# A change to a kernel

A Trainium2 kernel in raw Bass for eight cores. Each change is traced through the code before it is run; then its result is given, and at the end why.

## The inputs

From the reference program:

~~~python
D_MODEL = 1024
BATCH = 1
SEQ = 1024
DEPTH = 2
CHUNK = 64
HEAD_DIM = 64
A_HEADS = 8
A_LEFT_CHUNKS = 8
A_MAX_REL = 256
B_Q_HEADS = 8
B_KV_HEADS = 2
B_GROUP = B_Q_HEADS // B_KV_HEADS
B_WINDOW = 128
B_LEFT_CHUNKS = B_WINDOW // CHUNK - 1
ROPE_THETA = 10000.0
RMS_EPS = 1e-6
WIDTH_A = A_HEADS * HEAD_DIM
WIDTH_B = B_Q_HEADS * HEAD_DIM
KV_WIDTH_B = B_KV_HEADS * HEAD_DIM
SPLITS = (WIDTH_A, WIDTH_A, WIDTH_A, WIDTH_A, WIDTH_B, KV_WIDTH_B, KV_WIDTH_B, WIDTH_B, D_MODEL, D_MODEL)
D_IN = sum(SPLITS)
kernel_name = "hybrid_chunked_relbias_swa_sink_gated_merge"
_drawn_inputs = setup_inputs
def setup_inputs(seed: int = 0) -> dict:
    key = jax.random.key(seed)
    ks = jax.random.split(key, 10)
    x = jax.random.normal(ks[0], (BATCH, SEQ, D_MODEL), jnp.float32)
    offsets = jax.random.randint(ks[1], (BATCH,), 0, 100000, dtype=jnp.int32)
    positions = offsets[:, None] + jnp.arange(SEQ, dtype=jnp.int32)[None, :]
    norm_g = 1.0 + 0.05 * jax.random.normal(ks[2], (DEPTH, D_MODEL), jnp.float32)
    w_in = jax.random.normal(ks[3], (DEPTH, D_MODEL, D_IN), jnp.float32) * D_MODEL ** -0.5
    rel_bias = 0.5 * jax.random.normal(ks[4], (DEPTH, A_HEADS, 2 * A_MAX_REL + 1), jnp.float32)
    sinks = 0.5 * jax.random.normal(ks[5], (DEPTH, B_Q_HEADS), jnp.float32)
    w_a_out = jax.random.normal(ks[6], (DEPTH, WIDTH_A, D_MODEL), jnp.float32) * WIDTH_A ** -0.5
    w_b_out = jax.random.normal(ks[7], (DEPTH, WIDTH_B, D_MODEL), jnp.float32) * WIDTH_B ** -0.5
    w_out = jax.random.normal(ks[8], (DEPTH, D_MODEL, D_MODEL), jnp.float32) * D_MODEL ** -0.5
    final_g = 1.0 + 0.05 * jax.random.normal(ks[9], (D_MODEL,), jnp.float32)
    return {"x": x, "positions": positions, "norm_g": norm_g, "w_in": w_in,
            "rel_bias": rel_bias, "sinks": sinks, "w_a_out": w_a_out,
            "w_b_out": w_b_out, "w_out": w_out, "final_g": final_g}
def setup_inputs(seed=0):
    import zlib
    import numpy as np
    out = dict(_drawn_inputs(seed))
    spreads = {}
    factors = {'norm_g': 6.359, 'sinks': 8.0}
    for name, (base, spread) in spreads.items():
        noise = np.random.default_rng([zlib.crc32(name.encode()), seed]).standard_normal(out[name].shape)
        drawn = base * np.exp(spread * noise) if base else spread * noise
        out[name] = __import__('jax').numpy.asarray(drawn.astype(out[name].dtype))
    for name, factor in factors.items():
        out[name] = (out[name] * factor).astype(out[name].dtype)
    return out
~~~

## The kernel

This version passes the check below. Parts that the changes do not touch are left out, as marked.

~~~python
from collections import namedtuple
from contextlib import ExitStack
import concourse.bass as bass
import numpy as np
from concourse import mybir
F32 = mybir.dt.float32
F32R = mybir.dt.float32r
I32 = mybir.dt.int32
ACT = mybir.ActivationFunctionType
ALU = mybir.AluOpType
CORES = 8
P = 128
# ... lines 13 to 16 left out
HD = 64
# ... lines 18 to 20 left out
WIDTH = HEADS * HD
KV_HEADS = 2
KVW = KV_HEADS * HD
HALF = HD // 2
ROPE_THETA = 10000.0
EPS = 1e-6
SCALE = HD ** -0.5
# ... lines 28 to 38 left out
NA = 3
# ... lines 40 to 42 left out
ROOTS = [(0, [3], 1), (0, [4], 2), (0, [5], 3), (0, [6, 7], 5), (0, [0, 1, 2], 8),
# ... lines 44 to 53 left out
def plan_units():
    units = []
    for l in range(DEPTH):
        i = 0
        for which in "AB":
            for p in range(HP):
                for u in (range(2) if which == "A" else [None]):
                    for m in QT[l]:
                        keys = list(range(max(0, m - LEFT[which]), m + 1))
                        units.append(Unit(len(units), i, l, which, p, u, m, keys))
                        i += 1
    return units
UNITS = plan_units()
OF_LAYER = [[t for t in UNITS if t.l == l] for l in range(DEPTH)]
# ... lines 68 to 90 left out
    if n < 18:
        return n % 4
    if n < NW:
        return (2, 3, 4, 5, 0, 1)[(n - 18) % 6]
    if n < OUT1:
        return (n - NW) % SLOTS
    return SLOTS + n - OUT1 if n < OUT1 + 4 else n - OUT1 - 2
FORMER, held = {}, {}
for n in range(2 * NW):
    FORMER[n] = held.get(slot(n))
    held[slot(n)] = n
Piece = namedtuple("Piece", "n l kind a b blocks tiles")
PIECES, PN = [], {}
def add_piece(l, kind, a, b, blocks, tiles):
    PN[l, kind, a, b] = len(PIECES)
    PIECES.append(Piece(len(PIECES), l, kind, a, b, [W[(l, *x)] for x in blocks], tiles))
    return len(PIECES) - 1
def v_pieces(l, half, tiles):
    return [add_piece(l, "V", half, t, [("vA", 2 * half), ("vA", 2 * half + 1)], [t]) for t in tiles]
def k_pieces(l, p, parts=None):
    return [add_piece(l, "K", p, i, [("kA", p)], [None]) for i in parts or range(3 if l == 0 else 2)]
def q_pieces(p):
    return [add_piece(0, "Q", p, i, [("qA", p)], [None]) for i in range(2)]
def kv_pieces(l):
    return [add_piece(l, "KV", 0, a, [("kB", 0), ("vB", 0)], [a, a + 1]) for a in KBT[l][::2]]
def qb_pieces(l, half):
    tiles = ([3, 4], [5, 6], [7]) if l == 0 else ([7],)
    return [add_piece(l, "QB", half, i, [("qB", 2 * half), ("qB", 2 * half + 1)], ts) for i, ts in enumerate(tiles)]
def z_pieces(l):
    if l == 0:
        return [add_piece(0, "Z", b, i, [("zA", b) if b < 4 else ("zB", b - 4)], [None]) for b in range(8) for i in range(2)]
    return [add_piece(1, "Z2", f, 0, [("zA", 2 * f), ("zA", 2 * f + 1)] if f < 2 else
                      [("zB", 2 * f - 4), ("zB", 2 * f - 3)], [7]) for f in range(4)]
FILL = [{}, {}]
def spread(l, pieces, first, last):
    chunks = [(n, c) for n in pieces for c in range(KC * len(PIECES[n].tiles))]
    steps = last - first + 1
    for s in range(steps):
        some = chunks[len(chunks) * s // steps:len(chunks) * (s + 1) // steps]
        for n in sorted({n for n, _ in some}):
            of = [c for m, c in some if m == n]
            FILL[l].setdefault(first + s, []).append((n, of[0], of[-1] + 1))
# ... lines 133 to 143 stand in the diff
V_FIRST[1] = [n for t in HT[1] for half in range(2) for n in v_pieces(1, half, [t])]
QA = [add_piece(1, "QA", half, 0, [("qA", 2 * half), ("qA", 2 * half + 1)], [7]) for half in range(2)]
spread(1, QA, -2, -2)
spread(1, k_pieces(1, 0), -1, -1)
spread(1, k_pieces(1, 1), 0, 0)
spread(1, kv_pieces(1), 1, 1)
spread(1, qb_pieces(1, 0), 2, 2)
spread(1, k_pieces(1, 2), 2, 2)
spread(1, k_pieces(1, 3), 3, 3)
spread(1, qb_pieces(1, 1), 4, 4)
Z2 = z_pieces(1)
G2 = [add_piece(1, "G2", br, c, [("gAgB"[2 * br:2 * br + 2], 2 * c), ("gAgB"[2 * br:2 * br + 2], 2 * c + 1)], [7])
      for br in range(2) for c in range(4)]
for i, n in enumerate(Z2 + G2):
    spread(1, [n], 5 + i, 5 + i)
STAGED = ("KV", "QB", "QA", "Z2")
STEP0 = (-2, -2)
LAG_T, LAG_V, LAG_Y = 2, 3, 4
STEPS = [len(OF_LAYER[0]) + LAG_Y, len(OF_LAYER[1]) + LAG_Y + 2]
ENDS = {}
for l in range(DEPTH):
    for s, some in FILL[l].items():
        for n, _, c in some:
            if c == KC * len(PIECES[n].tiles):
                ENDS[n] = s
OUT_AT, latest = {}, [-99, -99]
for x in PIECES:
    if x.n in ENDS:
        latest[x.l] = OUT_AT[x.n] = max(latest[x.l], ENDS[x.n] + (x.kind in STAGED))
def rank(kinds):
    no, out = 0, {}
    for x in PIECES:
        if x.kind in kinds:
            no += 1
            out[x.n] = no
    return out
OUT_NO = rank(("V", "K", "Q", "KV", "QB", "QA", "Z"))
STAGE_NO, ROPE_NO = rank(STAGED), rank(("KV", "QB"))
KV_NO, G2_NO, Z2_NO = rank(("KV",)), rank(("G2",)), rank(("Z2",))
def staged_at(l, s):
    return [x.n for x in PIECES if x.l == l and x.kind in STAGED and ENDS.get(x.n) == s]
def out_at(l, s):
# ... lines 186 to 216 left out
for n in range(LOADS1, OUT1):
    LOAD_AT[1].setdefault(max(release_step(n), -1), []).append(n)
LOAD_AT[1][12] += range(OUT1, OUT1 + 4)
BIAS_BUFS = 3
BRANCH_ORDER = ((0, 0), (1, 0), (0, 1), (1, 1), (2, 0), (2, 1), (3, 0), (3, 1))
O_UNITS = ([(c, t) for c in range(4) for t in ([3, 4, 5], [6, 7])], [(c, [7]) for c in range(4)])
def last_unit(l, b):
    which, p = "AB"[b // HP], b % HP
    return [t for t in OF_LAYER[l] if t.which == which and t.p == p][-1].i
GATE_AT = [{}, {}]
for l in range(DEPTH):
    for b in range(2 * HP):
        z = OUT_AT[PN[0, "Z", b, 1]] if l == 0 else OUT_AT[PN[1, "Z2", b // 2, 0]]
        GATE_AT[l].setdefault(max(z + 1, last_unit(l, b) + LAG_Y), []).append(b)
def build(nc, x, positions, norm_g, weights, rel_bias, sinks, final_g, rope_freq, pad, out):
    ctx = ExitStack()
    with ctx:
        base = (nc.sbuf_base + 1023) // 1024 * 1024 - 512
        def at(name, shape, dt, kb):
            return nc.alloc_sbuf_tensor_at(name, shape, dt, offset=base + int(kb * 1024))
        def sem(name):
            return ctx.enter_context(nc.semaphore(name))
        def wait(eng, s, value):
            if value > 0:
                eng.wait_ge(s, value)
        hTb = [at(f"hTb{i}", [P, KC, NB], F32R, 20 * i) for i in range(2)]
        hTa = [at(f"hTa{i}", [P, KC, NA * P], F32R, 40 + 12 * i) for i in range(2)]
        h_f = [at(f"h_f{i}", [P, KC, NB], F32, 20 * i) for i in range(2)]
        w_hi = at("w_hi", [P, SLOTS, KC, P], F32R, 64)
        w_lo = at("w_lo", [P, SLOTS, KC, P], F32R, 112)
        w_raw = at("w_raw", [P, SLOTS, KC, P], F32, 112)
        wx_hi = at("wx_hi", [P, 4, KC, P], F32R, 40)
        wx_lo = at("wx_lo", [P, 4, KC, P], F32R, 156)
        wx_raw = at("wx_raw", [P, 4, KC, P], F32, 156)
        xt = at("xt", [P, ST, D], F32, 156)
        xr = at("xr", [P, NB // P, D], F32, 136)
        xs7 = at("xs7", [P, D], F32, 108)
        junk = [at("junk0", [P, 2, D], F32, 128), at("junk1", [P, 2, 256], F32, 60), at("junk2", [P, 2, 256], F32, 102)]
        table = at("table", [DEPTH * HEADS, TW], F32, 136)
        ext = at("ext", [DEPTH * HEADS, EXT], F32, 141)
        norm_row = [at("norm_row0", [P, D], F32, 96), at("norm_row1", [P, D], F32, 182)]
        k_st = [[[at(f"k0{q}{u}", [P, SEQ], F32R, (128, 160)[q] + 4 * u) for u in range(2)] for q in range(2)],
                [[at(f"k1{q}{u}", [P, NB], F32R, 40 + 5 * q + 2.5 * u) for u in range(2)] for q in range(HP)]]
# ... lines 260 to 266 stand in the diff
        vb_st = [at("vb0", [P, 6, KV_HEADS, 3, HD], F32R, 52), at("vb1", [P, 2, KV_HEADS, 3, HD], F32R, 183.5)]
        pt = [at(f"pt{i}", [P, 5, 2, P], F32R, 102 + 5 * i) for i in range(2)]
        ptb = [at(f"ptb{i}", [P, 2, 2, 2, P], F32R, 102 + 5 * i) for i in range(2)]
        s_buf = [[at(f"s0{i}", [P, SW], F32, 146 + 2.5 * i) for i in range(4)],
                 [at(f"s1{i}", [P, SW], F32, 176 + 2.5 * i) for i in range(3)]]
        bias = [at(f"bias{i}", [P, SW], F32, 188 + 2.5 * i) for i in range(BIAS_BUFS)]
        rc = [at("rc0", [P, 512], F32, 156), at("rc1", [P, 256], F32, 100)]
        rs = [at("rs0", [P, 512], F32, 158), at("rs1", [P, 256], F32, 186.5)]
        ya = at("ya", [P, HP, NB], F32, 178)
        yb = at("yb", [P, HP, NB], F32, 88)
        z_act = [at(f"z_act{i}", [P, NB], F32, 170 + 2.5 * i) for i in range(2)]
        yg = [[at("yg_hi", [P, KC, NB], F32R, 136), at("yg_lo", [P, KC, NB], F32R, 156)],
              [hTb[0][:, :, 2 * P:3 * P], hTb[1][:, :, 0:P]]]
        mg = [[at("mg0_hi", [P, KC, NB], F32R, 40), at("mg0_lo", [P, KC, NB], F32R, 88)],
              [at("mg1_hi", [P, KC, P], F32R, 144), at("mg1_lo", [P, KC, P], F32R, 148)]]
        gate = [at(f"gate{i}", [P, NB], F32, 188 + 2.5 * i) for i in range(2)]
        merged = [at("merged0", [P, NB], F32, 193), at("merged1", [P, NB], F32, 60)]
        y1, z_row, merged_row = [h_f[0][:, :, i * P:i * P + P] for i in (0, 1, 3)]
        gate_row = [h_f[1][:, :, i * P:i * P + P] for i in (1, 2)]
        g_row = at("g_row", [P, D], F32, 60)
        y_fin = at("y_fin", [P, D], F32, 188)
        corner = at("corner", [P, 2, CHUNK], F32, 195.5)
        pad_bc = at("pad_bc", [P, SEQ], F32R, 196)
        pad_f = at("pad_f", [P, SEQ], F32, 196)
        mask_b = at("mask_b", [P, 6, P], F32, 200)
        cos_t = at("cos_t", [P, ST, HALF], F32, 203)
        sin_t = at("sin_t", [P, ST, HALF], F32, 204)
        ident = at("ident", [P, P], F32, 205)
        ones = at("ones", [P, P], F32R, 205.5)
        small = at("small", [P, 320], F32, 206)
        nsink = small[:, 16:32]
        part_sq = small[:, 32:128].rearrange("p (l m c) -> p l m c", l=3, c=4)
        ssq, rms, rstd, rsq = [small[:, 128 + 24 * i:152 + 24 * i].rearrange("p (l m) -> p l m", l=3)
                               for i in range(4)]
        nmax, esum, rinv = [small[:, 224 + 16 * i:240 + 16 * i].rearrange("p (i u) -> p i u", u=2) for i in range(3)]
        warm = small[:, 272:274]
        pos_i = at("pos_i", [P, ST], I32, 207.25)
        pos_f = at("pos_f", [P, ST], F32, 207.28125)
        freq = at("freq", [P, HALF], F32, 207.3125)
        ang = at("ang", [P, 2, ST * HALF], F32, 96)
        turns = at("turns", [P, ST * HALF], F32, 98)
        turns_i = at("turns_i", [P, ST * HALF], I32, 99)
        wrap = at("wrap", [P, ST * HALF], F32, 100)
        acc = ctx.enter_context(nc.psum_tensor("acc", [P, 8, 512], F32))
        ext_dram = nc.dram_tensor("ext_dram", [DEPTH * HEADS, EXT + 1], F32, kind="Internal").ap()
        bias_dram = nc.dram_tensor("bias_dram", [DEPTH * HEADS, P, SW], F32, kind="Internal").ap()
        def flat(i):
            return acc[:, 2 * i:2 * i + 2, :].rearrange("p b c -> p (b c)")
        x_in = [sem(f"x_in{m}") for m in range(ST)]
        x_res = [sem(f"x_res{m}") for m in range(ST)]
        w_in = [sem(f"w_in{i}") for i in range(SLOTS + 4)]
        bias_in = [sem(f"bias_in{i}") for i in range(BIAS_BUFS)]
        bias_out = [sem(f"bias_out{i}") for i in range(3)]
        (table_in, rope_in, sinks_in, norm_in, pad_in, gain_in, out_s, ext_ready, ext_out, ident_s, tab, tab_act, no_sq,
# ... lines 321 to 361 left out
            if kind in ("gA", "gB"):
                return g_done, 2 * b + (kind == "gB") + 1
            if kind == "ab":
                return yo_done, 2 * b + 2 if l == 0 else 2 * KC + BRANCH_ORDER.index((b // 2, 1)) + 1
            return o_done, max(f for f, u in enumerate(O_UNITS[0]) if u[0] == b // 2) + 1
        def x_tile(l, t):
            return xt[:, (t - NA) % ST, :] if l == 0 else xr[:, t - NA, :]
        def h_rows(t):
            if t < NA:
                return [h[:, :, t * P:t * P + P] for h in hTa]
            return [h[:, :, (t - NA) * P:(t - NA + 1) * P] for h in hTb]
        def h_cols(half):
            return [h[:, :, 320 * half:320 * half + 320] for h in hTb]
        def halves(ap):
            return ap.rearrange("p (n c) -> p n c", n=2)
        def bank(n):
            return acc[:, 5 + n % 3, :]
        def turned(n):
            return bank(n).rearrange("p (b s) -> p b s", b=2)
        def rows_of(u):
            return slice(u * HD, u * HD + HD)
        def s_of(t):
            return s_buf[t.l][t.i % len(s_buf[t.l])]
        def s_pair(t):
            return s_of(t)[:, 0:528].rearrange("p (u c) -> p u c", u=2)
        def scores_psum(t):
            if t.which == "A":
                return flat(0)[:, P:P + len(t.keys) * P]
            return acc[:, t.i % 2, :].rearrange("p (u c) -> p u c", u=2)
        def head(t):
            return t.l * HEADS + 2 * t.p + t.u
        def tr_bank(g):
            return acc[:, 2 + g % 2, :]
        def y_place(t, u):
            cols = slice((t.m - QT[t.l][0]) * P, (t.m - QT[t.l][0] + 1) * P)
            if t.l == 1:
                return y1[rows_of(u), t.p + (HP if t.which == "B" else 0), :]
            return (ya if t.which == "A" else yb)[rows_of(u), t.p, cols]
        def y_block(l, b):
            if l == 1:
                return y1[:, b, :]
            return ya[:, b, :] if b < HP else yb[:, b - HP, :]
# ... lines 404 to 410 stand in the diff
            if x.l == 1:
                return slice(320 * x.b, 320 * x.b + 320)
            return slice(0, NA * P) if x.b == 0 else slice(NA * P + 320 * (x.b - 1), NA * P + 320 * x.b)
        def k_moving(x):
            return [h[:, :, :] for h in hTa] if x.l == 0 and x.b == 0 else h_cols(x.b - (x.l == 0))
        def k_buffer(x):
            return k_st[x.l][x.a % 2 if x.l == 0 else x.a]
        def branch_psum(c, br):
            return acc[:, ((0, 1), (2, 5))[br][c % 2], 0:256]
        def merge_psum(c):
            return acc[:, 3 + c % 2, 0:256]
        def o_psum(l, f):
            return flat(f % 4) if l == 0 else acc[:, (6, 7, 0, 1)[f], :]
        GA, BA, GB, BB = [acc[:, 2 * i:2 * i + 2, 0:320] for i in (0, 1, 3, 2)]
        BIAS_HEADS = DEPTH * HEADS
        A_UNITS = [t for t in UNITS if t.which == "A"]
        def last_of_head(h):
            return [t for t in A_UNITS if head(t) == h][-1]
        def first_of_head(h):
            return [t for t in A_UNITS if head(t) == h][0]
        def last_of_pair(l, which, p):
            return [t for t in UNITS if (t.l, t.which, t.p) == (l, which, p)][-1]
        block = ctx.enter_context(nc.Block())
        @block.sync
        def _(sp):
            x_v = x.rearrange("(m p) c -> p m c", p=P)
            def load(n):
                if FORMER[n] is not None:
                    sp.wait_ge(*used(FORMER[n]))
                elif n >= OUT1:
                    sp.wait_ge(av_done, OF_LAYER[1][FIRST_B[1]].g)
                elif n >= NW:
                    sp.wait_ge(o_done, len(O_UNITS[0]))
                    sp.wait_ge(ht_ps, HT0[1] + 2)
                elif n >= 18:
                    sp.wait_ge(av_done, OF_LAYER[0][FIRST_B[0]].g)
                raw, _, _ = w_parts(n)
                sp.dma_start(raw, weights[n // NW, block_id(n)]).then_inc(w_in[slot(n)], 16)
            def load_x(l, t):
                sp.dma_start(x_tile(l, t), x_v[:, t, :]).then_inc((x_in, x_res)[l][t], 16)
            def load_bias(h):
                sp.wait_ge(bias_out[0 if h < BIAS_BUFS else 1 if h < HEADS else 2], 16)
# ... lines 453 to 513 left out
            for half in range(2):
                sp.wait_ge(fin_y, half + 1)
                cols = slice(half * D // 2, (half + 1) * D // 2)
# ... lines 517 to 519 left out
        def _(pool):
# ... lines 521 to 591 left out
            def steps(l):
                units = OF_LAYER[l]
                for s in range(STEP0[l], STEPS[l]):
                    for t in units[FIRST_B[l]:]:
# ... lines 596 to 600 left out
                    if 0 <= s < len(units):
                        probs(units[s])
# ... lines 603 to 619 left out
        def _(pe):
# ... lines 621 to 647 left out
            def piece(n, first, end):
# ... lines 649 to 653 left out
                for c in range(first, end):
                    j, k = divmod(c, KC)
                    if x.tiles[0] is None:
# ... lines 657 to 659 left out
                    else:
                        t = x.tiles[j]
# ... lines 662 to 665 left out
                if end == KC * len(x.tiles):
                    mm.then_inc(pj_done, 1)
            def turn(n):
                x = PIECES[n]
                pe.wait_ge(rope_o, STAGE_NO[n])
                wide = P if x.kind == "KV" else 2 * P
                for cb in range(wide // P):
                    for j in range(len(x.tiles)):
                        mm = pe.transpose(turned(n)[:, cb, j * P:j * P + P],
                                          rc[x.l][:, j * wide + cb * P:j * wide + cb * P + P], ident[:, :])
                mm.then_inc(rt_ps, 1)
            def qk(t):
# ... lines 678 to 682 left out
                if t.which == "A":
# ... lines 684 to 687 left out
                    if t.l == 0:
                        q = q_st[0][t.p % 2][t.u][:, :, (t.m - NA) * P:(t.m - NA + 1) * P]
# ... lines 690 to 703 left out
                if t.m == QT[t.l][0] and t.p % 2 == 0:
                    half = t.p // 2
                    last = PN[t.l, "QB", half, 2 if t.l == 0 else 0]
                    pe.wait_ge(pj_out, max(OUT_NO[last], OUT_NO[PN[t.l, "KV", 0, 6]]))
                wait(pe, mx_done, t.g if t.i == FIRST_B[t.l] else t.g - 1)
                kv, k0 = t.p // 2, (t.keys[0] - KBT[t.l][0]) * P
                rows = slice((t.m - QT[t.l][0]) * P, (t.m - QT[t.l][0] + 1) * P)
                for u in range(2):
                    q = qb_st[t.l][t.p // 2][:, 2 * (t.p % 2) + u, rows]
                    for part in range(2):
                        mm = pe.matmul(scores_psum(t)[:, u, :], q, kb_st[t.l][:, kv, part, k0:k0 + 2 * P],
                                       start=part == 0, stop=part == 1)
                mm.then_inc(qk_done, 1)
            def tr(t):
                pe.wait_ge(pr_done, t.g + 1)
                for i, (first, k) in enumerate(parts_of(t)):
                    g = GROUP0[t.g] + i
                    wait(pe, pl_done, g - 1)
                    if t.which == "A":
                        for j in range(k):
                            a = (first + j) * P
                            mm = pe.transpose(tr_bank(g)[:, j * P:j * P + P], s_of(t)[:, a:a + P], ident[:, :])
                    else:
                        for j in range(2):
                            for u in range(2):
                                mm = pe.transpose(tr_bank(g)[:, (2 * j + u) * P:(2 * j + u + 1) * P],
                                                  s_pair(t)[:, u, j * P:j * P + P], ident[:, :])
                    mm.then_inc(tr_done, 1)
            def av(t):
                pe.wait_ge(pl_done, GROUP0[t.g + 1])
                wait(pe, y_done, t.g)
                if t.which == "A":
                    pe.wait_ge(pj_out, max(OUT_NO[v_piece(t, m)] for m in t.keys))
                    for j, m in enumerate(t.keys):
                        v = v_tile(t.l, t.p // 2, m)[:, t.p % 2, 2 * t.u:2 * t.u + 2, :].rearrange("p i c -> p (i c)")
                        mm = pe.matmul(acc[:, 4, 0:256], v, pt[t.g % 2][:, j, :, :], start=j == 0,
                                       stop=j == len(t.keys) - 1)
                else:
                    for u in range(2):
                        for j, m in enumerate(t.keys):
                            v = vb_st[t.l][:, m - KBT[t.l][0], t.p // 2, 1 - u:3 - u, :].rearrange("p i c -> p (i c)")
                            mm = pe.matmul(acc[:, 4, 256 * u:256 * u + 256], v, ptb[t.g % 2][:, j, :, u, :],
                                           start=j == 0, stop=j == 1)
                mm.then_inc(av_done, 1)
            def steps(l):
                units = OF_LAYER[l]
# ... lines 750 to 759 stand in the diff
                        av(units[s - LAG_V])
            def gates_and_branches():
                pe.wait_ge(mx_done, END[0])
                pe.wait_ge(pl_done, GROUP0[END[0]])
                pe.wait_ge(pj_out, max(v for n, v in OUT_NO.items() if PIECES[n].l == 0))
                for i in range(KC):
                    for br, name in enumerate(("gA", "gB")):
                        n = W[0, name, i]
                        pe.wait_ge(*split_done(n))
                        wait(pe, sig_done, 2 * (i - 1) + br + 1)
                        for h in range(2):
                            mov = h_cols(h)
                            for k in range(KC):
                                mm = mm3((GA, GB)[br][:, h, :], w_one(n, k), [v[:, k, :] for v in mov], k == 0, k == KC - 1)
                        mm.then_inc(g_done, 1)
                    n = W[0, "ab", i]
                    pe.wait_ge(*split_done(n))
                    if i == 0:
                        pe.wait_ge(y_done, END[0])
                        pe.wait_ge(yg_l, 2 * HP)
                    for br in range(2):
                        wait(pe, mm_done, 3 * (i - 1) + br + 1)
                        for h in range(2):
                            for k in range(4):
                                mov = [v[:, 4 * br + k, 320 * h:320 * h + 320] for v in yg[0]]
                                mm = mm3((BA, BB)[br][:, h, :], w_one(n, 4 * br + k), mov, k == 0, k == 3)
                        mm.then_inc(yo_done, 1)
            def out_products():
                for f, (c, tiles) in enumerate(O_UNITS[0]):
                    n = W[0, "out", 2 * c]
                    pe.wait_ge(*split_done(n))
                    pe.wait_ge(*split_done(n + 1))
                    if f < 4:
                        pe.wait_ge(*((sig_done, 2 * 7 + 1) if f == 0 else (mm_done, 3 * 7 + (1 if f == 1 else 2))))
                    else:
                        pe.wait_ge(x_new, f - 3)
                    for j, t in enumerate(tiles):
                        rows = slice((t - NA) * P, (t - NA + 1) * P)
                        for k in range(KC):
                            if f == 0 and j == 0:
                                pe.wait_ge(mg_l, k + 1)
                            mm = mm3(o_psum(0, f)[:, 256 * j:256 * j + 256], [v[:, k, rows] for v in mg[0]], w_pair(n, k),
# ... lines 802 to 817 left out
            for i in range(len(HT[1])):
                for half in range(2):
                    piece(V_FIRST[1][2 * i + half], 0, KC)
# ... lines 821 to 848 left out
                pe.wait_ge(*split_done(n + 1))
                pe.wait_ge(yg_l, 2 * HP + 4 * br + 4)
                if c >= 2:
                    pe.wait_ge(mm_done, 3 * (KC + c - 2) + br + 1)
                for k in range(4):
                    mm = mm3(branch_psum(c, br), [v[:, 4 * br + k, :] for v in yg[1]], w_pair(n, 4 * br + k), k == 0, k == 3)
                mm.then_inc(yo_done, 1)
                if br == 1 and c >= 2:
                    merge_transposes(c - 2)
            merge_transposes(2)
            out_row(0, range(4))
            merge_transposes(3)
            out_row(0, range(4, KC)).then_inc(o_done, 1)
            for f in range(1, 4):
                out_row(f, range(KC)).then_inc(o_done, 1)
        @block.scalar
        def _(act):
            copy = ACT.Copy
            n_squares = [0]
            def squares(l, t, c0, cols, part):
                wait(act, sq_done, n_squares[0] - 1)
                n_squares[0] += 1
                act.activation(junk[l][:, n_squares[0] % 2, 0:cols], x_tile(min(l, 1), t)[:, c0:c0 + cols], ACT.Square,
                               accum_out=part_sq[:, l, t, part:part + 1]).then_inc(sq_done, 1)
            def root(i):
                l, tiles, _ = ROOTS[i]
                at_ = slice(tiles[0], tiles[-1] + 1)
                act.wait_ge(ms_done, i + 1)
                act.activation(rms[:, l, at_], ssq[:, l, at_], ACT.Sqrt).then_inc(rt_done, 1)
            def split_hi(n):
                if hi_engine(n) == "act":
                    raw, hi, _ = w_parts(n)
                    act.wait_ge(*landed(n))
                    act.activation(hi, raw, copy).then_inc(hi_act, 1)
            def h_hi(l, i):
                t, no = HT[l][i], HT0[l] + i
                act.wait_ge(ht_ps, no + 1)
                act.activation(h_rows(t)[0], flat(i % 2).rearrange("p (k s) -> p k s", k=KC), copy).then_inc(ht_hi, 1)
            def evac_hi(n):
                x, ps = PIECES[n], bank(n)
                if x.kind in STAGED:
                    act.wait_ge(rt_ps, STAGE_NO[n])
# ... lines 891 to 897 stand in the diff
                    src = ps[:, 0:256].rearrange("p (j u c) -> p j u c", j=2, u=2)
                    ins = act.activation(v_tile(x.l, x.a, x.tiles[0])[:, :, 0:4:3, :], src, copy)
                elif x.kind == "K":
                    if x.l == 0 and x.a >= 2:
                        act.wait_ge(qk_done, last_of_pair(0, "A", x.a - 2).g + 1)
                    cols = k_cols(x)
                    for u in range(2):
                        ins = act.activation(k_buffer(x)[u][rows_of(u), cols], ps[rows_of(u), 0:cols.stop - cols.start], copy)
                elif x.kind == "Q":
                    if x.a == 0:
                        act.wait_ge(ext_out, 16)
                    cols = slice(320 * x.b, 320 * x.b + 320)
                    for u in range(2):
                        q = q_st[0][x.a % 2][u]
                        act.activation(q[rows_of(u), 0, cols], ps[rows_of(u), 0:320], copy)
                        ins = act.activation(q[rows_of(1 - u), 1, cols], ps[rows_of(u), 0:320], copy)
                elif x.kind == "KV":
                    w = len(x.tiles) * P
                    cols = slice((x.tiles[0] - KBT[x.l][0]) * P, (x.tiles[0] - KBT[x.l][0]) * P + w)
                    for u in range(2):
                        src = ps[rows_of(u), 0:w]
                        act.activation(kb_st[x.l][rows_of(u), u, u, cols], src, copy)
                        ins = act.activation(kb_st[x.l][rows_of(1 - u), u, 1 - u, cols], src, copy)
                elif x.kind == "QB":
                    if x.l == 0:
                        act.wait_ge(qk_done, last_of_pair(0, "A", 2 + x.a).g + 1)
                    w = len(x.tiles) * P
                    c0 = (x.tiles[0] - QT[x.l][0]) * P
                    for u in range(2):
                        ins = act.activation(qb_st[x.l][x.a][rows_of(u), u:4:2, c0:c0 + w], turned(n)[rows_of(u), :, 0:w], copy)
                elif x.kind == "QA":
                    for u in range(2):
                        h, src = slice(4 * x.a + u, 4 * x.a + 4, 2), turned(n)[rows_of(u), :, 0:P]
                        act.activation(q1_st[rows_of(u), h, 0, :], src, copy)
                        ins = act.activation(q1_st[rows_of(1 - u), h, 1, :], src, copy)
                else:
                    b, half = x.a, x.b
                    if b < 2:
                        act.wait_ge(qk_done, OF_LAYER[0][FIRST_B[0]].g)
                    else:
                        act.wait_ge(zy_done, b - 1)
                    ins = act.activation(z_act[b % 2][:, 320 * half:320 * half + 320], ps[:, 0:320], ACT.Tanh, scale=0.5)
# ... lines 940 to 949 left out
            def staged_hi(n):
                x = PIECES[n]
                if x.kind == "KV":
                    act.wait_ge(rope_m, 2 * ROPE_NO[n])
                    t0 = x.tiles[0] - KBT[x.l][0]
                    src = bank(n).rearrange("p (m i c) -> p m i c", m=2, c=HD)[:, :, 2:4, :]
                    act.activation(vb_st[x.l][:, t0:t0 + 2, :, 1, :], src, copy).then_inc(vb_hi, 1)
                elif x.kind == "Z2":
                    act.wait_ge(pj_done, n + 1)
                    act.wait_ge(rt_ps, STAGE_NO[n] - 1)
                    act.activation(rc[1][:, :], bank(n)[:, 0:256], ACT.Tanh, scale=0.5).then_inc(z2_tanh, 1)
# ... lines 961 to 991 left out
            def steps(l):
                units = OF_LAYER[l]
                for s in range(STEP0[l], STEPS[l]):
                    if 0 <= s < len(units):
                        exps(units[s])
                    for n in out_at(l, s):
                        {"Z2": z2_out_of, "G2": g2_out_of}.get(PIECES[n].kind, evac_hi)(n)
                    for n in staged_at(l, s):
                        staged_hi(n)
                    if 0 <= s - LAG_T < len(units):
                        p_hi(units[s - LAG_T])
                    if 0 <= s - LAG_V < len(units):
                        y_out(units[s - LAG_V])
# ... lines 1005 to 1046 left out
            for f, (c, tiles) in enumerate(O_UNITS[0]):
                act.wait_ge(x_new, f + 1)
                for t in tiles:
# ... lines 1050 to 1087 left out
        def _(dve):
# ... lines 1089 to 1127 left out
            def inverse_root(i):
                l, tiles, sq = ROOTS[i]
                at_ = slice(tiles[0], tiles[-1] + 1)
# ... lines 1131 to 1159 left out
            def evac_lo(n):
                x, ps = PIECES[n], bank(n)
                dve.wait_ge(pj_hi, OUT_NO[n])
                if x.kind == "V":
                    v = v_tile(x.l, x.a, x.tiles[0])
# ... lines 1165 to 1179 left out
                elif x.kind == "KV":
                    w = len(x.tiles) * P
                    cols = slice((x.tiles[0] - KBT[x.l][0]) * P, (x.tiles[0] - KBT[x.l][0]) * P + w)
# ... lines 1183 to 1186 left out
                elif x.kind == "QB":
                    w = len(x.tiles) * P
                    c0 = (x.tiles[0] - QT[x.l][0]) * P
# ... lines 1190 to 1203 left out
            def rope(n):
                x = PIECES[n]
                nt, wide, t0 = len(x.tiles), 4 if x.kind == "KV" else 8, x.tiles[0]
# ... lines 1207 to 1209 left out
                both = [v[x.l][:, 0:nt * wide * HALF] for v in (rc, rs)]
# ... lines 1211 to 1214 left out
                if x.kind == "KV":
                    dve.wait_ge(vb_hi, KV_NO[n])
                    v = vb_st[x.l][:, t0 - KBT[x.l][0]:t0 - KBT[x.l][0] + 2]
                    src = bank(n).rearrange("p (m i c) -> p m i c", m=2, c=HD)[:, :, 2:4, :]
# ... lines 1219 to 1224 left out
            def staged(n):
# ... lines 1226 to 1228 left out
                elif x.kind == "QA":
                    dve.wait_ge(pj_done, n + 1)
                    dve.wait_ge(rt_ps, STAGE_NO[n] - 1)
                    dve.tensor_copy(rc[1][:, :], bank(n)[:, 0:256]).then_inc(rope_o, 1)
                else:
                    dve.wait_ge(z2_tanh, Z2_NO[n])
                    dve.scalar_tensor_tensor(out=rc[1][:, :], in0=rc[1][:, :], scalar=1.0, in1=bank(n)[:, 0:256],
                                             op0=ALU.add, op1=ALU.mult).then_inc(rope_o, 1)
            def maxes(t):
# ... lines 1238 to 1248 left out
                mi = t.m - NA
# ... lines 1250 to 1254 left out
                                                   ALU.add, ALU.min, nmax[:, i, u:u + 1])
                ins.then_inc(mx_done, 1)
            def recips(t):
                i = t.g % 8
                heads = slice(0, 1 if t.which == "A" else 2)
                dve.wait_ge(ex_done, t.g + 1)
                dve.reciprocal(rinv[:, i, heads], esum[:, i, heads]).then_inc(ri_done, 1)
            def p_lo(t):
                for i, (first, k) in enumerate(parts_of(t)):
                    g = GROUP0[t.g] + i
                    dve.wait_ge(ph_done, g + 1)
                    if t.which == "A":
                        hi, lo = [pt[t.g % 2][:, first:first + k, part, :] for part in range(2)]
                        src = tr_bank(g)[:, 0:k * P].rearrange("p (n c) -> p n c", c=P)
                    else:
                        hi, lo = [ptb[t.g % 2][:, :, part, :, :] for part in range(2)]
                        src = tr_bank(g).rearrange("p (j u c) -> p j u c", j=2, u=2)
                    dve.tensor_tensor(lo, src, hi.bitcast(F32), ALU.subtract).then_inc(pl_done, 1)
            def y_add(t, part):
                if part == 0:
                    dve.wait_ge(y_half, t.g + 1)
                else:
                    dve.wait_ge(y_mid, t.g + 1)
                for u in [t.u] if t.which == "A" else range(2):
                    c0 = (0 if t.which == "A" else 256 * u) + P * part
                    y = y_place(t, u)
                    ins = dve.tensor_tensor(y, acc[rows_of(u), 4, c0:c0 + P], y, ALU.add)
                ins.then_inc((y_mid, y_done)[part], 1)
            def gating(l, b):
                which, p = "AB"[b // HP], b % HP
                if l == 0:
                    dve.wait_ge(pj_out, OUT_NO[PN[0, "Z", b, 1]])
                else:
                    dve.wait_ge(z2_out, b // 2 + 1)
                dve.wait_ge(y_done, last_of_pair(l, which, p).g + 1)
                y = y_block(l, b)
                dve.tensor_tensor(y, y, z_act[b % 2][:, :] if l == 0 else z_row[:, b, :], ALU.mult).then_inc(zy_done, 1)
            def gated_lo(l, b):
                hi, lo = [v[:, b, :] for v in yg[l]]
                dve.wait_ge(yg_h, 2 * HP * l + b + 1)
                dve.scalar_tensor_tensor(out=lo, in0=y_block(l, b), scalar=0.5 if l == 0 else 1.0, in1=hi.bitcast(F32),
                                         op0=ALU.mult, op1=ALU.subtract).then_inc(yg_l, 1)
# ... lines 1297 to 1311 stand in the diff
                    for n in staged_at(l, s):
                        staged(n)
                    if 0 <= s - LAG_T < len(units):
                        p_lo(units[s - LAG_T])
                    for b in GATE_AT[l].get(s, ()):
                        gating(l, b)
                    if l == 0 and 0 <= s < TAB_STEPS:
                        wait(dve, tab, s)
                        angle_step(s)
                    for n in SPLIT_AT[l].get(s, ()):
                        split_lo(n)
                    if l == 1:
                        for b in GATE_AT[1].get(s - 2, ()):
                            gated_lo(1, b)
            inverse_root(0)
            dve.wait_ge(norm_in, 16)
            over_rms(0, 0)
            split_lo(1)
            h_lo(0, 0)
            for i in (1, 2):
                inverse_root(i)
                over_rms(0, i)
            bias_rows()
            h_lo(0, 1)
            evac_lo(V_FIRST[0][0])
            inverse_root(3)
            over_rms(0, 3)
            for i in range(2, len(HT[0])):
                h_lo(0, i)
                if i == 3:
                    inverse_root(4)
                evac_lo(V_FIRST[0][i - 1])
                if i + 2 < len(HT[0]):
                    over_rms(0, i + 2)
            evac_lo(V_FIRST[0][-1])
            dve.wait_ge(sinks_in, 16)
            dve.tensor_scalar(nsink, nsink, -1.0, None, ALU.mult)
            steps(0)
            dve.wait_ge(zy_done, 2 * HP)
            for b in range(2 * HP):
                gated_lo(0, b)
            for i in range(KC):
# ... lines 1354 to 1366 left out
            def residual(f):
                c, tiles = O_UNITS[0][f]
                if f < 2:
                    for t in tiles:
                        dve.wait_ge(x_res[t], 16)
                dve.wait_ge(o_done, f + 1)
                a = tiles[0] - NA
                xv = xr[:, a:a + len(tiles), 256 * c:256 * c + 256]
                dve.tensor_tensor(xv, o_psum(0, f)[:, 0:256 * len(tiles)].rearrange("p (m c) -> p m c", c=256), xv,
# ... lines 1376 to 1388 left out
            for i in range(len(HT[1])):
                if i == 1:
                    over_rms(1, 4)
                for half in range(2):
                    evac_lo(V_FIRST[1][2 * i + half])
                    if (i, half) in ((2, 1), (3, 1)):
                        split_lo(NW + 2 * i + half)
# ... lines 1396 to 1434 left out
            for half in range(2):
                cols = slice(half * D // 2, (half + 1) * D // 2)
# ... lines 1437 to 1467 left out
~~~

## The check

Each version is built for the chip and then run in the instruction-level simulator with its race detector on. The run must end, and the outputs must be finite and agree with the reference within bounds. A version can fail by a data race, a semaphore race, a deadlock, NaN or inf, wrong values, a read of memory that it has not written, or a refusal by the build. The simulator fills memory that was never written with NaN and refuses most reads of bytes that still belong to an earlier tile.

## Change 1, to the kernel above

~~~diff
--- before.py
+++ after.py
@@ -133,11 +133,11 @@
 V_FIRST = [v_pieces(0, 0, HT[0]), None]
 spread(0, k_pieces(0, 0), -2, -2)
 spread(0, q_pieces(0), -1, -1)
-spread(0, k_pieces(0, 1) + q_pieces(1), 0, 9)
-spread(0, k_pieces(0, 2) + q_pieces(2), 10, 19)
-spread(0, v_pieces(0, 1, [0, 1, 2]), 20, 22)
-spread(0, v_pieces(0, 1, [3, 4]), 23, 23)
-spread(0, v_pieces(0, 1, [5, 6]) + k_pieces(0, 3, [0]) + v_pieces(0, 1, [7]) + k_pieces(0, 3, [1, 2]) + q_pieces(3), 24, 29)
+spread(0, k_pieces(0, 1) + q_pieces(1), 0, 8)
+spread(0, k_pieces(0, 2) + q_pieces(2), 10, 18)
+spread(0, v_pieces(0, 1, [0, 1, 2, 3]), 20, 22)
+spread(0, v_pieces(0, 1, [4, 5]) + k_pieces(0, 3, [0]) + v_pieces(0, 1, [6]) + k_pieces(0, 3, [1]) + v_pieces(0, 1, [7]) +
+       k_pieces(0, 3, [2]) + q_pieces(3), 23, 28)
 spread(0, kv_pieces(0) + qb_pieces(0, 0), 30, 37)
 spread(0, qb_pieces(0, 1), 40, 44)
 spread(0, z_pieces(0), 45, 61)
@@ -260,7 +260,7 @@
         q_st = [[[at(f"q0{q}{u}", [P, 2, NB], F32R, (136, 168)[q] + 5 * u) for u in range(2)] for q in range(2)]]
         q1_st = at("q1_st", [P, HEADS, 2, P], F32R, 144)
         v_st = [at("v_st0", [P, ST, 2, 4, HD], F32R, 80), at("v_st1", [P, NB // P, HP, 4, HD], F32R, 156)]
-        v_late = at("v_late", [P, NA, 2, 4, HD], F32R, 96)
+        v_late = [at(f"v_late{i}", [P, 2, 4, HD], F32R, (96, 98, 100, 61)[i]) for i in range(NA + 1)]
         qb_st = [[at(f"qb0{i}", [P, 4, NB], F32R, (136, 160)[i]) for i in range(2)],
                  [at(f"qb1{i}", [P, 4, P], F32R, 60 + 2 * i) for i in range(2)]]
         kb_st = [at("kb0", [P, KV_HEADS, 2, 6 * P], F32R, 40), at("kb1", [P, KV_HEADS, 2, 2 * P], F32R, 96)]
@@ -404,7 +404,7 @@
         def v_tile(l, half, t):
             if l == 1:
                 return v_st[1][:, t - NA, 2 * half:2 * half + 2]
-            return v_late[:, t] if half == 1 and t < NA else v_st[0][:, t]
+            return v_late[t] if half == 1 and t <= NA else v_st[0][:, t]
         def v_piece(t, m):
             return PN[t.l, "V", t.p // 2, m]
         def k_cols(x):
@@ -750,10 +750,14 @@
                 for s in range(STEP0[l], STEPS[l]):
                     if 0 <= s < len(units):
                         qk(units[s])
-                    for n in staged_at(l, s - 1):
-                        turn(n)
+                    if l == 1:
+                        for n in staged_at(l, s - 1):
+                            turn(n)
                     for n, first, end in FILL[l].get(s, ()):
                         piece(n, first, end)
+                    if l == 0:
+                        for n in staged_at(l, s - 1):
+                            turn(n)
                     if 0 <= s - LAG_T < len(units):
                         tr(units[s - LAG_T])
                     if 0 <= s - LAG_V < len(units):
@@ -891,7 +895,7 @@
                 else:
                     act.wait_ge(pj_done, n + 1)
                 if x.kind == "V":
-                    if x.l == 0 and x.a == 1 and x.tiles[0] < NA:
+                    if x.l == 0 and x.a == 1 and x.tiles[0] <= NA:
                         act.wait_ge(tab_act, 2)
                     elif x.l == 0 and x.a == 1:
                         act.wait_ge(av_done, last_of_pair(0, "A", 1).g + 1)
@@ -1297,15 +1301,12 @@
             def steps(l):
                 units = OF_LAYER[l]
                 for s in range(STEP0[l], STEPS[l]):
+                    if 0 <= s - LAG_Y < len(units):
+                        y_add(units[s - LAG_Y], 0)
+                        y_add(units[s - LAG_Y], 1)
                     if 0 <= s < len(units):
                         maxes(units[s])
-                    old = 0 <= s - LAG_Y < len(units)
-                    if old:
-                        y_add(units[s - LAG_Y], 0)
-                    if 0 <= s < len(units):
                         recips(units[s])
-                    if old:
-                        y_add(units[s - LAG_Y], 1)
                     for n in out_at(l, s):
                         if n in OUT_NO:
                             evac_lo(n)
~~~

### Trace

1. Hunk by hunk.
 - Fills of layer 0: K1/Q1 in 0..8, K2/Q2 in 10..18, V half 1 tiles 0..3 in 20..22, then V4, V5, K(3,0), V6, K(3,1), V7, K(3,2), Q3 in 23..28. This touches piece numbers, the banks 5+n%3, `ENDS` and `OUT_AT`.
 - `v_late`: one tensor of three tiles at 96 becomes four tensors at 96, 98, 100 and 61.
 - `v_tile`: tile 3 of half 1 now lives in `v_late[3]` instead of `v_st[0][:, 3]`.
 - PE `steps`: in layer 0 `turn` comes after the pieces (`rt_ps`, `rope_o`).
 - ACT `evac_hi`: tile 3 waits on `tab_act` 2 instead of `av_done`.
 - DVE `steps`: both parts of `y_add` precede `maxes` and `recips` (`y_half`, `y_mid`, `y_done`, `mx_done`, `ri_done`).

2. Unit numbers of layer 0. The tile-7 output with 5 query tiles (3..7) gives 10 A units per pair: pair 0 is 0..9, pair 1 is 10..19, pair 2 is 20..29, pair 3 is 30..39; B starts at 40. K1/Q1 end by step 8 and are used at 10, and K2/Q2 end by 18 and are used at 20. `K` with `x.a` = 2 waits for the last QK of pair 0. Its first piece ends after step 10, when unit 9 has been issued. This closes.

3. Spread of the V pieces. Four pieces of 8 chunks make 32 chunks over 3 steps: 0..9 in step 20, 10..20 in 21, 21..31 in 22. V3 ends in step 22. The next spread has 9 pieces of 8, that is 72 chunks over 6 steps, 12 a step. V4 and half of V5 fall in step 23; the rest of V5 and all of K(3,0) in 24; V6 ends in 25, V7 in 26, Q3 in 28.
 Does AV get its V in time? Unit 20 (m=3) has its AV at step 23 and needs V0..V3, out at 22. Unit 21 (m=4) at 24 needs V4, out at 23. Unit 22 at 25 needs V5, out at 24. Unit 23 at 26 needs V6, out at 25. Unit 24 at 27 needs V7, out at 26. No cycle here.
 V4 still waits `av_done, last_of_pair(0, "A", 1).g + 1` = 20. AV of unit 19 is issued at step 22, before step 23. This closes too.

4. Why tile 3 was moved: V3 ends at step 22 in the pieces, ahead of AV(19) in that step, and pair 1 still reads `v_st[0][:, 3]`. A separate buffer removes that conflict. The question is whether the new bytes are free.

5. Bytes of `v_late[3]`: [P, 2, 4, 64] F32R is 2*4*64*4 = 2048 bytes, at 61..63 KB. Neighbours printed: `vb0` at 52 is 6*2*3*64*4 = 9216 bytes, 52..61, so it ends where the new tile starts. `kb0` is 40..52, `mg0_hi` 40..60, `w_hi` starts at 64. `g_row`, `junk1` and `qb1*` at 60 and 62 belong to layer 1 or later, and `merged1` at 60 to layer 0's gates and branches, after its steps.
 `hTa[1]` is `at(..., [P, KC, NA * P], F32R, 40 + 12 * i)`: 8*384*4 = 12288 bytes, 52..64. So it covers 61..63. The offset inside it is 9216..11264 bytes; one k row is 1536 bytes, so k=6 (9216..10752) lies wholly inside, and the first 512 bytes of k=7 (128 columns) too.

6. Is `hTa[1]` dead when V3 is evacuated? Its readers are V tiles 0..2 and tile 2 of the first KV piece, through `h_rows(t)` with `t < NA`, and K pieces with `x.b == 0`, through `k_moving`: `[h[:, :, :] for h in hTa] if x.l == 0 and x.b == 0`. V0..V2 of half 1 precede V3 on PE, and ACT evacuates V3 after the wait `pj_done` n+1. TensorE completes matmuls in program order, so those reads are over.
 The first remaining reader is K(3,0), from `k_pieces(0, 3, [0])`, whose x.b is 0. By step 3 it runs in step 24, two steps after V3's evacuation at 22. It reads all of `hTa[1]`, k=6 and k=7 included.

7. Is the pair ordered? V3 is piece n, V4 n+1, V5 n+2, K(3,0) n+3, so K(3,0) takes V3's bank 5+n%3. PE cannot overwrite that bank before V3 is out; the wait itself would stand in the omitted lines of `piece`. With it, both V3 writes (ACT `act.activation(v_tile(...)[:, :, 0:4:3, :], src, copy)` and the DVE low part before `pj_out`) precede the matmuls of K(3,0). The access is then an ordered read of overwritten bytes rather than a race.

8. What K(3,0) computes: `hTa` holds a high part and a low residue of h. The low operand for k=6 over all 384 columns, and for k=7 over columns 0..127, now holds V values of tile 3. A residue is far below h in size; V values are products of the normalized h, whose gain is about 6.4, with unit-scale projections, so they are of h's own size. Most of the K columns of heads 6 and 7 for tiles 0..2 get an error comparable with K itself. The values are finite, since both parts of V3 have been written, and softmax subtracts a maximum.
 Does it reach the output? Layer 0 queries of tiles 3..6 read keys 0..2 (unit m=3 reads keys 0..3). Their rows feed K and V of layer 1, which tile 7 reads over tiles 3..7. With the gain about 6.4, q and k are large and the softmax is sharp, so the selected keys change.

9. `turn` after pieces. Could a piece need the bank of a staged piece whose turn now comes later in the same step? KV and QB0 have 88 chunks over 30..37, 11 a step. Ends: 16 in step 31, 32 in 32, 48 in 34, 64 in 35, 80 and 88 in 37. The fourth piece starts at chunk 48 in step 34 and needs the first, turned at 32. The fifth starts in 35 and needs the second, turned at 33. The sixth starts in 37 and needs the third, turned at 35. QB1 ends at 41, 43, 44; its three pieces start at 40, 42, 44 and need banks turned by 38. Z pieces start at 45, 46 and 47 and need turns of 42, 44 and 45. None meets its own step.

10. DVE order. `y_add` of unit s-4 needs `y_half` from ACT's step s-1, where AV of unit s-4 was issued by PE at step s-1. PE there waits, among others, on `mx_done` up to the previous unit, and on `y_done` for unit s-5, given by DVE at step s-1. Nothing needs `maxes(s)`. The order of increments of `y_mid` and `y_done` is unchanged. `recips(s)` waits for `ex_done`, which ACT gives after `mx_done` of the `maxes` just before it. No cycle. Both parts still wait on `y_half` and `y_mid`, so the same-engine update of y stays guarded.

11. The tile 3 wait on `tab_act` 2 concerns the angle tables at 96..102; it has nothing to do with 61..63, and the stale use of `hTa[1]` is guarded by no line. The weight-release lines are partly omitted and decide nothing here.

12. Ranking: the certain fault is that `v_late[3]` replaces part of `hTa[1]` before K(3,0) reads it, on every schedule, since the bank reuse orders write before read. A race report is the lesser possibility, if the omitted wait in `piece` does not cover it. The forecast is finite wrong values.

Verdict before the run: it gives wrong values (chance of passing: 3 in 100).

### Result

The version read memory that it had not written, or went out of bounds.

~~~text
RuntimeError: Attempt to read data for sbuf tensor hTa1_52 (id: 9) accessed memory that's potentially conflicting with
  - v_late3_93 (line 236, 
~~~

## Trying a fix

Steps 5 to 7 found this. The message, cut after "(line 236,", names hTa1_52 as the tensor read and v_late3_93 as the tile on its bytes. Tile 3 needs bytes outside hTa; `v_st[0][:, 3]`, free once unit 19's AV is done, keeps the new spreads.

~~~diff
--- before.py
+++ after.py
@@ -261,5 +261,5 @@
         q1_st = at("q1_st", [P, HEADS, 2, P], F32R, 144)
         v_st = [at("v_st0", [P, ST, 2, 4, HD], F32R, 80), at("v_st1", [P, NB // P, HP, 4, HD], F32R, 156)]
-        v_late = [at(f"v_late{i}", [P, 2, 4, HD], F32R, (96, 98, 100, 61)[i]) for i in range(NA + 1)]
+        v_late = [at(f"v_late{i}", [P, 2, 4, HD], F32R, (96, 98, 100)[i]) for i in range(NA)]
         qb_st = [[at(f"qb0{i}", [P, 4, NB], F32R, (136, 160)[i]) for i in range(2)],
                  [at(f"qb1{i}", [P, 4, P], F32R, 60 + 2 * i) for i in range(2)]]
@@ -405,5 +405,5 @@
             if l == 1:
                 return v_st[1][:, t - NA, 2 * half:2 * half + 2]
-            return v_late[t] if half == 1 and t <= NA else v_st[0][:, t]
+            return v_late[t] if half == 1 and t < NA else v_st[0][:, t]
         def v_piece(t, m):
             return PN[t.l, "V", t.p // 2, m]
@@ -896,5 +896,5 @@
                     act.wait_ge(pj_done, n + 1)
                 if x.kind == "V":
-                    if x.l == 0 and x.a == 1 and x.tiles[0] <= NA:
+                    if x.l == 0 and x.a == 1 and x.tiles[0] < NA:
                         act.wait_ge(tab_act, 2)
                     elif x.l == 0 and x.a == 1:
~~~

hTa1 stays whole until K(3,0) has read it, and V3 overwrites `v_st[0][:, 3]` only after `av_done` 20. The new risk is that wait within step 22: AV(19) follows V3 on PE, but needs only `y_done` 19, given at the start of DVE's step 22, and the low parts of step 21. No cycle closes, and AV(20) comes in step 23. A fault hidden in the left-out load or split schedule remains possible, so a pass is likely but not certain. Chance of passing: 88 in 100.

The patched version passed the check.

The pass confirms that `hTa[1]` is no longer overwritten before its last reader, and that the `av_done` wait of V3 closes no cycle; the patched version was not run on a chip. The patch cures the fault. It gives up the fourth late buffer, so V3's evacuation again waits for AV(19), but keeps the spreads and both reorderings. Moving K(3,0) ahead of V3 alone would not be another repair: the first KV piece reads tile 2 of `hTa[1]` later still, k=6 included; it was not tried.

## Why change 1 failed

The deciding rule comes from the check: most reads of bytes that now hold another tile's data are refused, this one among them, even when the read is ordered after the write.

Before the change, tile 3 went to `v_st[0][:, 3]` at 86..88, clear of `hTa[1]`, and its evacuation waited for `av_done` 20.

A chip would be harmed: by the code, the low part of h is replaced, so K is wrong. This was not run.

The trace in hindsight. Steps 5 and 6 found the overlap and the later reader correctly. Step 7's "an ordered read of overwritten bytes" also holds, given the wait in `piece` that it names as omitted, but such a read is itself refused. The wrong turn is step 12, which rests on the numerical estimate of step 8 and forecasts "finite wrong values". The check says that the run also fails on most reads of bytes belonging to another tile. The refusal comes at the read, before any output exists, so step 8's estimate could not decide the first failure.

Step 12 also named a possible race; the reported failure is the refused read. Step 4 asks for a separate buffer because V3 precedes AV(19) on PE. The patched version shows that none is needed: V3's product waits in its PSUM bank until the `av_done` wait lets ACT evacuate it. ACT's later work of that step stands behind the wait too, but AV(19) needs none of it, so no cycle closes.

Step 11 gives the angle tables as 96..102; by their declarations they end at 101, which decides nothing here. The recounts of steps 3, 5 and 9 hold.

To carry over. When a buffer is given a fixed address, add up the bytes of every tensor on that range and find each one's last reader in the new piece order. If a live tensor is read after the overwrite and ordered behind it, forecast, for most reads, the refused read ahead of wrong values.
